# A change to a kernel

A Trainium2 kernel in raw Bass. Each change is traced through the code before it is run; then its result is given, and at the end why.

## The inputs

From the reference program:

~~~python
D_MODEL = 2048
BATCH = 1
SEQ = 256
DEPTH = 1
N_META = 16
GRID_W = 64
ROW_WIN = 8
COL_WIN = 16
NA_HEAD_DIM = 64
NA_WIDTH = D_MODEL // 2
NA_HEADS = NA_WIDTH // NA_HEAD_DIM
SSM_WIDTH = D_MODEL // 2
SSM_GROUP = 16
SSM_GROUPS = SSM_WIDTH // SSM_GROUP
SSM_STATE = 64
DT_MIN = 1e-3
DT_MAX = 1e-1
D_FF = ((8 * D_MODEL // 3 + 255) // 256) * 256
CONV_W = 3
RMS_EPS = 1e-6
IN_SPLITS = [NA_WIDTH, 2 * NA_WIDTH, 3 * NA_WIDTH, 3 * NA_WIDTH + SSM_WIDTH,
             3 * NA_WIDTH + SSM_WIDTH + D_MODEL]
IN_COLS = 3 * NA_WIDTH + SSM_WIDTH + 2 * D_MODEL
kernel_name = "hybrid_natten_s5_convffn_encoder"
_drawn_inputs = setup_inputs
def setup_inputs(seed: int = 0) -> dict:
    key = jax.random.key(seed)
    ks = jax.random.split(key, 24)
    f32 = jnp.float32
    G, N, C = SSM_GROUPS, SSM_STATE, SSM_GROUP
    def nrm(k, shape, scale):
        return jax.random.normal(k, shape, f32) * scale
    n_idx = jnp.arange(N, dtype=f32)
    lam_re = -0.5 + 0.01 * jax.random.normal(ks[5], (DEPTH, 2, G, N), f32)
    lam_im = math.pi * n_idx + 0.01 * jax.random.normal(ks[6], (DEPTH, 2, G, N), f32)
    log_step = jax.random.uniform(ks[7], (DEPTH, 2, G), f32, math.log(DT_MIN), math.log(DT_MAX))
    b_scale = (2.0 * C) ** -0.5
    c_scale = (2.0 * N) ** -0.5
    return {
        "x": nrm(ks[0], (BATCH, SEQ, D_MODEL), 1.0),
        "meta_tokens": nrm(ks[1], (N_META, D_MODEL), 1.0),
        "norm1_g": 1.0 + nrm(ks[2], (DEPTH, D_MODEL), 0.02),
        "w_in": nrm(ks[3], (DEPTH, D_MODEL, IN_COLS), D_MODEL ** -0.5),
        "na_rpb": nrm(ks[4], (DEPTH, NA_HEADS, 2 * ROW_WIN - 1, 2 * COL_WIN - 1), 0.02),
        "ssm_lam_re": lam_re,
        "ssm_lam_im": lam_im,
        "ssm_log_step": log_step,
        "ssm_b_re": nrm(ks[8], (DEPTH, 2, G, N, C), b_scale),
        "ssm_b_im": nrm(ks[9], (DEPTH, 2, G, N, C), b_scale),
        "ssm_c_re": nrm(ks[10], (DEPTH, 2, G, C, N), c_scale),
        "ssm_c_im": nrm(ks[11], (DEPTH, 2, G, C, N), c_scale),
        "ssm_d": nrm(ks[12], (DEPTH, SSM_WIDTH), 1.0),
        "w_glu": nrm(ks[13], (DEPTH, SSM_WIDTH, SSM_WIDTH), SSM_WIDTH ** -0.5),
        "w_proj_na": nrm(ks[14], (DEPTH, NA_WIDTH, D_MODEL), NA_WIDTH ** -0.5),
        "w_proj_ssm": nrm(ks[15], (DEPTH, SSM_WIDTH, D_MODEL), SSM_WIDTH ** -0.5),
        "w_out": nrm(ks[16], (DEPTH, D_MODEL, D_MODEL), D_MODEL ** -0.5),
        "norm2_g": 1.0 + nrm(ks[17], (DEPTH, D_MODEL), 0.02),
        "w_up": nrm(ks[18], (DEPTH, D_MODEL, 2 * D_FF), D_MODEL ** -0.5),
        "conv_w": nrm(ks[19], (DEPTH, CONV_W, D_FF), CONV_W ** -0.5),
        "conv_b": nrm(ks[20], (DEPTH, D_FF), 0.01),
        "w_down": nrm(ks[21], (DEPTH, D_FF, D_MODEL), D_FF ** -0.5),
        "final_g": 1.0 + nrm(ks[22], (D_MODEL,), 0.02),
    }
def setup_inputs(seed=0):
    import zlib
    import numpy as np
    out = dict(_drawn_inputs(seed))
    spreads = {}
    factors = {'norm1_g': 8.0,
     'na_rpb': 23.808,
     'ssm_lam_re': 64.0,
     'ssm_lam_im': 27.286,
     'ssm_log_step': 25.911,
     'ssm_b_re': 39.76,
     'ssm_b_im': 39.432,
     'ssm_c_re': 39.392,
     'ssm_c_im': 39.568,
     'norm2_g': 3.647,
     'conv_b': 23.946,
     'final_g': 7.971}
    for name, (base, spread) in spreads.items():
        noise = np.random.default_rng([zlib.crc32(name.encode()), seed]).standard_normal(out[name].shape)
        drawn = base * np.exp(spread * noise) if base else spread * noise
        out[name] = __import__('jax').numpy.asarray(drawn.astype(out[name].dtype))
    for name, factor in factors.items():
        out[name] = (out[name] * factor).astype(out[name].dtype)
    return out
~~~

## The kernel

This version passes the check below. Parts that the changes do not touch are left out, as marked.

~~~python
import math
from contextlib import ExitStack
import numpy as np
import concourse.bass as bass
from concourse import mybir
D_MODEL = 2048
SEQ = 256
N_META = 16
GRID_W = 64
ROW_WIN = 8
COL_WIN = 16
DH = 64
HEADS = (D_MODEL // 2) // DH
HALF = D_MODEL // 2
GROUP = 16
GROUPS = HALF // GROUP
# ... lines 17 to 22 stand in the diff
LIVE = N_META - 2
NL = L - LIVE
KT = D_MODEL // P
KH = HALF // P
FT = D_FF // P
DEPTH = 4
UNIT = 1024
CB = 256
UKT = UNIT // CB
CHUNK = 4
NCH = L // CHUNK
PAIRS = GROUPS // 2
# ... lines 35 to 49 left out
def encoder_block(nc, x, meta, norm1_g, w_in, rpb, lam_re, lam_im, log_step, b_re, b_im, c_re, c_im,
                  ssm_d, w_glu, w_proj_na, w_proj_ssm, w_out, norm2_g, w_up, conv_w, conv_b, w_down,
                  final_g, out):
    F = mybir.dt.float32
    R = mybir.dt.float32r
# ... lines 55 to 57 left out
    ds = bass.ds
# ... lines 59 to 65 left out
    with ctx:
# ... lines 67 to 81 left out
        vm = nc.alloc_sbuf_tensor_at("v_meta", [N_META, KH, P], F, offset=o_tr)
# ... lines 83 to 95 left out
        X = at("scan_states", 0, [P, NCH + 1, 2 * DIRS, PAIRS])
# ... lines 97 to 103 left out
        stg = at("qkv_stage", o_u + 8704, [P, 2, 2, L])
        vst = at("v_stage", o_u + 8704 + 4352, [P, 3, CB])
# ... lines 106 to 109 left out
        CC = at("c_slots", o_p + 12288, [P, DIRS * PAIRS, 3, GROUP])
# ... lines 111 to 137 left out
        qm = at("q_meta", o_r + 21504, [P, KH, 2])
        km = at("k_meta", o_r + 21568, [P, KH, N_META])
# ... lines 140 to 144 left out
        S = at("scores", o_a + 13472, [P, 2, 2, L])
# ... lines 146 to 163 left out
        ps = ctx.enter_context(nc.psum_tensor("ps", [P, 8, 512], F))
# ... lines 165 to 169 left out
        s_used = sem("unit_consumed")
# ... lines 171 to 175 left out
        s_sq_used = sem("square_tile_summed")
# ... lines 177 to 180 left out
        s_nl = sem("norm_lo_made")
# ... lines 182 to 190 left out
        s_u = sem("u_chunks_ready")
        s_kev = sem("qkv_block_copied")
        s_kst = sem("qk_stored")
        s_vtd = sem("v_block_copied")
        s_vtp = sem("v_transposed")
        s_vcp = sem("v_copied")
        s_vst = sem("v_stored")
# ... lines 198 to 220 left out
        s_nm = sem("row_max_ready")
        s_e = sem("exp_made")
        s_p = sem("probs_ready")
        s_ptps = sem("probs_transposed")
        s_ptsb = sem("probs_copied")
        s_pv = sem("pv_summed")
        s_ah = sem("attn_hi_made")
        s_al = sem("attn_lo_made")
# ... lines 229 to 236 left out
        s_g = sem("gates_made")
# ... lines 238 to 241 left out
        s_mx = sem("mix_made")
        s_mh = sem("mix_hi_made")
        s_ml = sem("mix_lo_made")
        s_h1 = sem("h1_block_added")
        s_c = sem("conv_started")
        s_cd = sem("conv_made")
        s_ge = sem("hidden_gelu_made")
        s_fm = sem("hidden_made")
        s_fh = sem("hidden_hi_made")
        s_fl = sem("hidden_lo_made")
# ... lines 252 to 257 left out
        U_U, U_K, U_V, U_Q, U_G = 0, 16, 32, 48, 64
# ... lines 259 to 264 left out
        ITERS_IN = 2
# ... lines 266 to 270 left out
        def _(sp):
            sp.dma_start(xtok[0:N_META, 0, :], meta).then_inc(s_x, 16)
            sp.dma_start(xtok[N_META:P, 0, :], x[0, 0:P - N_META, :]).then_inc(s_x, 16)
            sp.dma_start(xtok[:, 1, :], x[0, P - N_META:2 * P - N_META, :]).then_inc(s_x, 16)
            sp.dma_start(xtok[0:N_META, 2, :], x[0, 2 * P - N_META:SEQ, :]).then_inc(s_x, 16)
            def load(base_u, k, src):
                if isinstance(base_u, int) and base_u + k < DEPTH:
                    pass
                else:
                    sp.wait_ge(s_lo, base_u + (k - DEPTH + 1))
                dst = slot(raw, k)
                if len(src.shape) == 3:
                    dst = dst.rearrange("p (t c) -> p t c", t=src.shape[1])
                sp.dma_start(dst, src).then_inc(s_raw[k % DEPTH], 16)
# ... lines 285 to 288 left out
            sp.wait_ge(s_xt, KT)
            sp.dma_start(xT_d, x0T[:, :, :].rearrange("p k t -> p (k t)")).then_inc(s_spill, 16)
            with sp.Fori(1, ITERS_IN) as i:
                load_in(U_U, 3 * HALF, i)
            sp.wait_ge(s_pad2, 16)
# ... lines 294 to 296 left out
            for first, col0 in ((U_K, HALF), (U_V, 2 * HALF), (U_Q, 0)):
                with sp.Fori(0, ITERS_IN) as i:
                    load_in(first, col0, i)
            load_in(U_G, 4 * HALF, 0, range(4))
            sp.wait_ge(s_pad3, 16 * GRID_W)
            sp.wait_ge(s_kst, 16 * 16)
            sp.wait_ge(s_vst, 16 * 8)
            sp.wait_ge(s_ysb, PAIRS)
# ... lines 305 to 314 stand in the diff
                                 v_d[0:2 * P, ds(b * P, P)].rearrange("(k p) c -> p k c", p=P)).then_inc(s_qkv[j], 16)
                    sp.dma_start(vs[0:N_META, j, 2, :], v_d[2 * P:L, ds(b * P, P)]).then_inc(s_qkv[j], 16)
                    for hh in range(2):
                        for r in range(QROWS):
                            row = b * (2 * DROWS) + (hh * DROWS + GRID_ROWS - 1 - QROWS - r)
                            sp.dma_start(bi[GRID_W * r:GRID_W * (r + 1), 2 * j + hh, :, :], skew_d[:, ds(row, EWIN), :])\
# ... lines 321 to 330 left out
            sp.wait_ge(s_used, U_PROJ)
            sp.wait_ge(s_spill, 16)
            sp.dma_start(xT[:, :, :].rearrange("p k t -> p (k t)"), xT_d).then_inc(s_xre, 16)
# ... lines 334 to 361 left out
        def norm_lo(pool, which, n):
            with pool.Fori(0, KT // DEPTH) as i:
                for k in range(DEPTH):
                    pool.wait_ge(s_nh, DEPTH * i + (KT * which + k + 1))
                    pool.tensor_tensor(hnl[:, ds(DEPTH * i + k, 1), 0:n].rearrange("p k n -> p (k n)"), tr[:, k, 0:n],
                                       hnh[:, ds(DEPTH * i + k, 1), 0:n].rearrange("p k n -> p (k n)").bitcast(F),
                                       ALU.subtract).then_inc(s_nl, 1)
# ... lines 369 to 383 left out
        def g_make(eng, pair, sl, d, t1, t2):
# ... lines 385 to 394 left out
            eng.tensor_tensor(b, pi.to_broadcast(full), c1.to_broadcast(full), ALU.mult)
            eng.drain()
# ... lines 397 to 402 stand in the diff
            pool.memset(padt[:, :], 0.0)
            pool.drain()
# ... lines 405 to 423 left out
            pool.wait_ge(s_pad1, 16)
            pool.dma_start(pad_d[:, GRID_W - COL_WIN:GRID_W - COL_WIN + RPB_COLS].rearrange("(h d) c -> h d c", h=HEADS),
# ... lines 426 to 432 stand in the diff
                                   stg[:, k, m, 0:n]).then_inc(s_kst, 16)
            def k_or_q(first, blocks_before, dst):
                with pool.Fori(0, ITERS_IN) as i:
# ... lines 436 to 449 stand in the diff
                    pool.dma_start(v_d[2 * P:L, ds(col, CB)], vst[0:N_META, 2, :]).then_inc(s_vst, 16)
            k_or_q(U_Q, 4, q_d)
            pool.wait_ge(s_pd, 1)
            pool.memset(Bm[:, :, :, :, :], 0.0)
            def w_bwd(p, k):
                pool.wait_ge(s_wtp, p + (k - 1)) if not (isinstance(p, int) and p + k < 2) else None
# ... lines 456 to 489 left out
            norm_lo(pool, 1, NL)
            split_loop(pool, lo_unit, U_UP, FT // 4, 16)
# ... lines 492 to 497 stand in the diff
            act.dma_start(drow[:, 0, :], ssm_d[0].rearrange("(q c) -> q c", q=PAIRS)).then_inc(s_par, 16)
            for n, g in enumerate((norm1_g[0], norm2_g[0], final_g)):
                act.dma_start(grow[n * KT:(n + 1) * KT, :], g.rearrange("(k p) -> k p", p=P)).then_inc(s_par, 16)
            for n in range(3):
                act.dma_start(crow[n % 2 * FT:(n % 2 + 1) * FT, n // 2, :],
                              conv_w[0, n].rearrange("(k p) -> k p", p=P)).then_inc(s_par, 16)
            act.dma_start(crow[FT:2 * FT, 1, :], conv_b[0].rearrange("(k p) -> k p", p=P)).then_inc(s_par, 16)
# ... lines 505 to 508 left out
            for r, c in enumerate((c_re, c_im)):
                for d in range(DIRS):
                    act.dma_start(cnat[:, d, :, r, :],
                                  c[0, d].rearrange("(k g) c n -> (g c) k n", k=KH)).then_inc(s_par, 16)
            for k in range(DEPTH):
                hi_unit(act, 0, k)
            def norm_squares(which, lo, n):
                src = xT if which else x0T
                with act.Fori(0, KT // 2) as i:
# ... lines 518 to 524 stand in the diff
                act.activation(rstd[:, 0:n], rstd[:, 0:n], ACT.Sqrt).then_inc(s_sd, 1)
            def norm_hi(which, n):
                with act.Fori(0, KT // DEPTH) as i:
                    for k in range(DEPTH):
                        act.wait_ge(s_nt, DEPTH * i + (KT * which + k + 1))
# ... lines 530 to 541 left out
            for d in range(DIRS):
                for q in range(2):
                    n = 2 * d + q
                    act.wait_ge(s_ctp, n + 1)
                    for h in range(2):
                        hs = slice(64 * h, 64 * h + 64)
                        for sl, part, sign in ((0, 0, 1.0), (1, 1, -1.0), (2, 0, -1.0)):
                            src = ps[64 * part:64 * part + 64, 4 + n % 2, :].rearrange("p (q g c) -> p q g c", g=2, c=GROUP)
                            last = act.activation(CC[hs, d * PAIRS + 16 * q:d * PAIRS + 16 * (q + 1), sl, :],
                                                  src[:, :, h, :], ACT.Copy, scale=sign)
                    last.then_inc(s_ccp, 1)
# ... lines 553 to 567 left out
            def tm_copy(p, k):
# ... lines 569 to 571 left out
                for j in range(CHUNK):
                    lo = (CHUNK - 1 - j) * 2 * GROUP
                    last = act.activation(Tm[32 * j:32 * j + 32, k % 2, :], ps[0:32, 4 + k % 2, lo:lo + P], ACT.Copy)
                last.then_inc(s_tm, 1)
# ... lines 576 to 580 left out
            act.wait_ge(s_ysb, PAIRS)
            act.activation(yT[:, :, LIVE:L], yT[:, :, LIVE:L], ACT.Gelu_apprx_tanh).then_inc(s_yg, 1)
# ... lines 583 to 604 stand in the diff
                att_exp(i, 0)
# ... lines 606 to 617 left out
            act.activation(ptm[:, :], ps[0:N_META, 2, 0:2 * HEADS], ACT.Copy).then_inc(s_m6, 1)
# ... lines 619 to 621 left out
            with act.Fori(0, 8) as i:
                for k in range(2):
                    for n in range(4):
                        hi_unit(act, (U_G + DEPTH) + 8 * i, 4 * k + n)
                    act.wait_ge(s_used, 8 * i + (U_G + 4 * (k + 1)))
                    for m in range(2):
                        last = act.activation(gates[:, ds(4 * i + (2 * k + m), 1), :].rearrange("p k n -> p (k n)"),
                                              ps[:, 2 * k + m, 0:NL], ACT.Sigmoid)
                    last.then_inc(s_g, 1)
            for q in range(2):
                for n in range(4):
                    hi_unit(act, U_GLU + DEPTH, 4 * q + n)
                act.wait_ge(s_used, U_GLU + 4 * (q + 1))
                if q:
                    act.wait_ge(s_z, 4)
                for m in range(4):
                    act.activation(gt[:, m, :], ps[:, 4 * q + m, 0:NL], ACT.Sigmoid).then_inc(s_sg, 1)
# ... lines 639 to 641 left out
            with act.Fori(0, 4) as i:
                for k in range(2):
# ... lines 644 to 654 stand in the diff
                for k in range(2):
                    for n in range(4):
# ... lines 657 to 663 stand in the diff
                                       scale=cvw[:, ds(f + FT, 1)], bias=cvw[:, ds(f + 3 * FT, 1)]).then_inc(s_c, 1)
# ... lines 665 to 676 stand in the diff
            act.wait_ge(s_h2, 1)
# ... lines 678 to 683 stand in the diff
            for j in range(1, CHUNK):
                last = dve.tensor_copy(drow[:, j, :], drow[:, 0, :])
            last.then_inc(s_rows, 1)
            for k in range(KT):
# ... lines 688 to 695 left out
            def norm(which, lo, n):
                dve.wait_ge(s_ss, which + 1)
                dve.tensor_scalar(rstd[:, 0:n], ps[:, 6, 0:n], 1.0 / D_MODEL, EPS, ALU.mult, ALU.add).then_inc(s_var, 1)
                dve.wait_ge(s_sd, which + 1)
                dve.reciprocal(rstd[:, 0:n], rstd[:, 0:n])
                dve.drain()
                src = xT if which else x0T
# ... lines 703 to 710 stand in the diff
                                op0=ALU.mult, op1=ALU.mult).then_inc(s_nt, 1)
# ... lines 712 to 804 left out
            dve.nop().then_inc(s_pd, 1)
            dve.wait_ge(s_spill, 16)
            with dve.Fori(0, ITERS_IN) as i:
                for k in range(2):
                    dve.wait_ge(s_used, 8 * i + (U_U + 4 * (k + 1)))
                    for m in range(2):
                        for b in range(PB):
                            for j in range(CHUNK):
                                src = ps[32 * b:32 * b + 32, 2 * k + m, 0:L].rearrange("p (c j) -> p j c", j=CHUNK)
                                pair = i * (4 * PB) + ((2 * k + m) * PB + b)
# ... lines 815 to 858 stand in the diff
                    dve.wait_ge(s_wtp, p + (k - 1))
                w_make(dve, p + k, k % 2, 0, t1v, t2v).then_inc(s_wd, 1)
                dve.drain()
            def s_copy(p, k):
                dve.wait_ge(s_sps, p + (k + 1))
                dst = X[:, 1:NCH + 1, :, ds(p + k, 1)].rearrange("p c r q -> p (r q) c")
                src = ps[:, 6 + k % 2, 0:4 * NCH].rearrange("p (r c) -> p r c", c=NCH)
                dve.tensor_copy(dst[:, 0:2, :], src[:, 0:2, :])
                dve.tensor_copy(dst[:, 2:4, :], src[:, 2:4, ::-1]).then_inc(s_ssb, 1)
# ... lines 868 to 891 left out
            dve.nop().then_inc(s_scan, 1)
# ... lines 893 to 897 left out
            def y_copy(p, i, k):
                dve.wait_ge(s_yps, p + (k + 1))
                b = k % PB
                for j in range(CHUNK):
                    js = slice(32 * j, 32 * j + 32)
                    dst = yT[32 * b:32 * b + 32, ds(i, 1), :].rearrange("p a (c j) -> p j (a c)", j=CHUNK)[:, j, :]
                    last = dve.scalar_tensor_tensor(
                        out=dst, in0=U[js, ds(p + k, 1), :].rearrange("p a c -> p (a c)"), scalar=drep[js, ds(p + k, 1)],
                        in1=ps[js, 6 + k % 2, 0:NCH], op0=ALU.mult, op1=ALU.add)
                last.then_inc(s_ysb, 1)
# ... lines 908 to 919 left out
            dve.tensor_tensor(ygl[:, :, :], yT[:, :, LIVE:L], ygh[:, :, :].bitcast(F), ALU.subtract).then_inc(s_ygl, 1)
            def att_scores(i, k):
# ... lines 922 to 930 stand in the diff
                    dve.scalar_tensor_tensor(
                        out=S[:, k % 2, t, N_META:L], in0=ps[:, bank + t, N_META:L], scalar=SCALE,
                        in1=bi[:, k, e0:e0 + GRID_ROWS, :].rearrange("p a b -> p (a b)"), op0=ALU.mult, op1=ALU.add)
                dve.tensor_scalar(S[:, k % 2, :, 0:N_META], ps[:, bank:bank + 2, 0:N_META], SCALE, None, ALU.mult)
# ... lines 935 to 937 left out
                dve.tensor_scalar(stat[:, k, 0, :], stat[:, k, 0, :], -1.0, None, ALU.mult).then_inc(s_nm, 1)
            def att_norm(i, k):
# ... lines 940 to 942 left out
                for t in range(2):
                    last = dve.tensor_scalar(S[:, k % 2, t, :], S[:, k % 2, t, :], stat[:, k, 1, t:t + 1], None, ALU.mult)
                last.then_inc(s_p, 1)
            def att_lo(i, j):
                dve.wait_ge(s_ah, 2 * i + (j + 1))
                dve.tensor_tensor(anl[:, ds(2 * i + j, 1), 2:NL].rearrange("p k n -> p (k n)"), ps[:, 6 + j, 0:SEQ],
                                  anh[:, ds(2 * i + j, 1), 2:NL].rearrange("p k n -> p (k n)").bitcast(F),
                                  ALU.subtract).then_inc(s_al, 1)
# ... lines 951 to 978 left out
            dve.tensor_tensor(anl[:, :, 0:2], ps[:, 3, 0:2 * KH].rearrange("p (b t) -> p b t", t=2),
                              anh[:, :, 0:2].bitcast(F), ALU.subtract).then_inc(s_al, 1)
            for n in range(KH):
# ... lines 982 to 984 left out
                dve.tensor_tensor(mt[:, n % 4, :], yT[:, n, LIVE:L], gt[:, n % 4, :], ALU.mult).then_inc(s_z, 1)
                if n % 4 == 3:
# ... lines 987 to 993 stand in the diff
                    dve.wait_ge(s_used, 8 * i + (U_PROJ + 4 * (k + 1)))
                    for m in range(2):
                        f = 4 * i + (2 * k + m)
                        dve.tensor_tensor(mt[:, 2 * k + m, :], ps[:, 4 * k + m, 0:NL],
                                          gates[:, ds(f, 1), :].rearrange("p k n -> p (k n)"), ALU.mult)
                        dve.tensor_tensor(gt[:, 2 * k + m, :], ps[:, 4 * k + 2 + m, 0:NL],
                                          gates[:, ds(f + KT, 1), :].rearrange("p k n -> p (k n)"), ALU.mult)
                    dve.drain()
                    for m in range(2):
                        dve.tensor_tensor(mt[:, 2 * k + m, :], mt[:, 2 * k + m, :], gt[:, 2 * k + m, :], ALU.add).then_inc(s_mx, 1)
# ... lines 1004 to 1010 left out
            with dve.Fori(0, 4) as i:
                for k in range(2):
                    dve.wait_ge(s_used, 8 * i + (U_OUT + 4 * (k + 1)))
                    for m in range(2):
                        h = xT[:, ds(4 * i + (2 * k + m), 1), LIVE:L].rearrange("p k n -> p (k n)")
                        last = dve.tensor_tensor(h, h, ps[:, 2 * k + m, 0:NL], ALU.add)
                    last.then_inc(s_h1, 1)
            norm(1, LIVE, NL)
            with dve.Fori(0, FT // 4) as i:
                for k in range(2):
                    for m in range(2):
# ... lines 1022 to 1024 left out
                        dve.scalar_tensor_tensor(out=c, in0=ps[:, 4 * k + m, 1:NL - 1], scalar=cvw[:, ds(f, 1)], in1=c,
                                                 op0=ALU.mult, op1=ALU.add)
                        dve.drain()
                        dve.scalar_tensor_tensor(out=cv[:, k, m, 0:SEQ - 1], in0=ps[:, 4 * k + m, 3:NL],
                                                 scalar=cvw[:, ds(f + 2 * FT, 1)], in1=cv[:, k, m, 0:SEQ - 1],
# ... lines 1030 to 1036 stand in the diff
                        f = 4 * i + (2 * k + m)
                        dve.wait_ge(s_fh, f + 1)
                        dve.tensor_tensor(al[:, ds(f, 1), :].rearrange("p k n -> p (k n)"), ge[:, k, m, :],
                                          ah[:, ds(f, 1), :].rearrange("p k n -> p (k n)").bitcast(F),
                                          ALU.subtract).then_inc(s_fl, 1)
            dve.wait_ge(s_used, U_END)
            for m in range(0, KT, 2):
                h = xT[:, m:m + 2, N_META:L]
                last = dve.tensor_tensor(h, h, ps[:, m // 2, :].rearrange("p (a b) -> p a b", a=2), ALU.add)
            last.then_inc(s_h2, 1)
            norm(2, N_META, SEQ)
            for k in range(KT):
# ... lines 1049 to 1053 left out
                if k % DEPTH == DEPTH - 1:
                    n = k // DEPTH
                    dve.wait_ge(s_ot, n + 1)
                    for t in range(2):
                        last = dve.tensor_copy(otok[:, t, 512 * n:512 * (n + 1)], ps[:, 2 * (n % 2) + t, :])
                    dve.drain()
# ... lines 1060 to 1065 stand in the diff
                for q in range(units):
                    k = k0 + q
                    pe.wait_ge(s_lo, base_u + (k + 1))
                    for m in range(2):
                        for t in range(UKT):
                            kt = q * UKT + t
                            cols = slice(t * CB + m * P, t * CB + (m + 1) * P)
# ... lines 1073 to 1076 left out
                    ins.then_inc(s_used, 1)
            pe.wait_ge(s_x, 64)
            pe.wait_ge(s_const, 2)
            for k in range(KT):
# ... lines 1081 to 1085 left out
                nc.tensor.transpose(ps[:, k % 4, 2 * P:L], xtok[0:N_META, 2, cs], ident[0:N_META, 0:N_META]).then_inc(s_xtp, 1)
# ... lines 1087 to 1095 left out
            def norm_sums(which, n):
                for k in range(KT):
# ... lines 1098 to 1104 stand in the diff
                d, q = n // 2, n % 2
                if n >= 2:
                    pe.wait_ge(s_ccp, n - 1)
                for b in range(4):
# ... lines 1109 to 1134 stand in the diff
                                                        stg[:, k, m, t * P:(t + 1) * P], ident[:, :])
                                ins = nc.tensor.transpose(ps[0:N_META, 5 + 2 * k, m * P:(m + 1) * P],
                                                          stg[:, k, m, 2 * P:L], ident[:, :])
                            ins.then_inc(s_vtp, 1)
# ... lines 1139 to 1205 left out
            def scores(i, k):
                j, hh = k // 2, k % 2
# ... lines 1208 to 1225 stand in the diff
                                            S[:, k % 2, t, c * P:(c + 1) * P], ident[:, :])
                    ins = nc.tensor.transpose(ps[0:N_META, 2 * (k % 2) + t, L:L + P], S[:, k % 2, t, 2 * P:L], ident[:, :])
# ... lines 1228 to 1236 stand in the diff
                mm(o, vs[:, j, 1, hs], PT[:, k % 2, SEQ:2 * SEQ], start=False, stop=False)
                mm(o, vs[0:N_META, j, 2, hs], PT2[:, k % 2, :], start=False, stop=True).then_inc(s_pv, 1)
            with pe.Fori(0, HEADS // 4) as i:
# ... lines 1240 to 1246 left out
                scores(i, 3)
                probs_t(i, 2)
# ... lines 1249 to 1255 stand in the diff
                ins = mm(ps[0:2, hh, b * N_META:(b + 1) * N_META], qm[hs, b, :], km[hs, b, :], start=True, stop=True)
            ins.then_inc(s_m1, 1)
            pe.wait_ge(s_m4, 1)
            for h in range(HEADS):
                b, hh = h // 2, h % 2
                ins = nc.tensor.transpose(ps[0:N_META, 2, 2 * h:2 * h + 2], sm[:, hh, b, :], ident[0:2, 0:2])
            ins.then_inc(s_m5, 1)
            pe.wait_ge(s_m6, 1)
            for h in range(HEADS):
                b, hh = h // 2, h % 2
# ... lines 1266 to 1296 stand in the diff
                pe.wait_ge(s_lo, base_u + (k + 1))
                xh = ah[:, kt, :] if isinstance(kt, int) else ah[:, ds(kt, 1), :].rearrange("p k n -> p (k n)")
                xl = al[:, kt, :] if isinstance(kt, int) else al[:, ds(kt, 1), :].rearrange("p k n -> p (k n)")
                for m in range(8):
                    g = 8 * (k % 2) + m
                    o = ps[:, g // 2, (g % 2) * SEQ:(g % 2 + 1) * SEQ]
                    cols = slice(m * P, (m + 1) * P)
                    mm(o, slot(whi, k)[:, cols], xh, start=first and g % 2 == 0, stop=False, skip_group_check=True)
# ... lines 1305 to 1311 stand in the diff
                for k in range(4):
                    down(U_DOWN + 4 * i, 2 * i + k // 2, k, False, False)
            for k in range(4):
                down(U_END - 4, FT - 2 + k // 2, k, False, k >= 2)
            norm_sums(2, SEQ)
            for n in range(KT // DEPTH):
                if n >= 2:
                    pe.wait_ge(s_oc, n - 1)
                for k in range(DEPTH):
                    pe.wait_ge(s_nt, 2 * KT + DEPTH * n + k + 1)
# ... lines 1322 to 1343 left out
~~~

## The check

Each version is built for the chip and then run in the instruction-level simulator with its race detector on. The run must end, and the outputs must be finite and agree with the reference within bounds. A version can fail by a data race, a semaphore race, a deadlock, NaN or inf, wrong values, a read of memory that it has not written, or a refusal by the build. The simulator fills memory that was never written with NaN and refuses most reads of bytes that still belong to an earlier tile. The race detector takes semaphore waits and drains, with what follows from them, as order. Queue order serves between TensorE's matmuls and transposes, except in the row-tile case below; on another engine it does not order a compute instruction's write after an earlier compute instruction's read, whatever the distance. It also counts as data races, when nothing orders them, two engines on one PSUM bank and 32-partition quadrant, reads included; two matmuls from different row tiles of one tiling mode into one bank and quadrant; and two Pool instructions in which different Q7 cores both read or both write the same 16 partitions, the cores being counted from each operand's start partition. A wait on an engine's compute instruction covers its earlier compute instructions. Most reads of SBUF or PSUM bytes last written under another tensor's name are refused, padding included.

## Change 1, to the kernel above

~~~diff
--- before.py
+++ after.py
@@ -17,6 +17,7 @@
 STATE = 64
 D_FF = ((8 * D_MODEL // 3 + 255) // 256) * 256
 EPS = 1e-6
+SEED = 3
 DIRS = 2
 P = 128
 L = N_META + SEQ
@@ -305,10 +306,7 @@
             with sp.Fori(0, KH // 2) as i:
                 for j in range(2):
                     b = 2 * i + j
-                    free = 4 * i + (2 * j - 2)
-                    if j == 1:
-                        sp.wait_ge(s_pv, 4 * i)
-                    sp.wait_ge(s_pv, 4 * i)
+                    sp.wait_ge(s_pv, 4 * i + (2 * j - 2 + SEED))
                     sp.dma_start(qs[:, j, :], q_d[ds(b, 1), :, :].rearrange("b p t -> p (b t)")).then_inc(s_qkv[j], 16)
                     sp.dma_start(ks[:, j, :], k_d[ds(b, 1), :, :].rearrange("b p t -> p (b t)")).then_inc(s_qkv[j], 16)
                     sp.dma_start(vs[:, j, 0:2, :],
@@ -397,6 +395,7 @@
             return eng.tensor_tensor(Gn[:, sl, d, :, :], t1[:, :, :], t2[:, :, :], ALU.add)
         @block.gpsimd
         def _(pool):
+            pool.sem_inc(s_nl, SEED)
             pool.memset(ones[:, :], 1.0).then_inc(s_const, 1)
             pool.memset(ident[:, :], 0.0)
             pool.memset(mask[:, :], 0.0)
@@ -426,7 +425,7 @@
                            rpb[0, :, ROW_WIN - GRID_ROWS:ROW_WIN - GRID_ROWS + DROWS, :]).then_inc(s_pad2, 16)
             norm_lo(pool, 0, L)
             split_loop(pool, lo_unit, U_U, ITERS_IN, 8)
-            def store_block(i, k, first, dst):
+            def store_block(i, k, dst):
                 for m in range(2):
                     n = dst.shape[2]
                     pool.dma_start(dst[ds(4 * i + (2 * k + m), 1), :, :].rearrange("b p t -> p (b t)"),
@@ -436,14 +435,14 @@
                     for k in range(2):
                         for n in range(4):
                             lo_unit(pool, (first + DEPTH) + 8 * i, 4 * k + n)
-                        pool.wait_ge(s_kev, 2 * i + (blocks_before + k + 1))
-                        store_block(i, k, first, dst)
+                        pool.wait_ge(s_kev, 2 * i + (blocks_before + k + 1) + SEED)
+                        store_block(i, k, dst)
             k_or_q(U_K, 0, k_d)
             with pool.Fori(0, ITERS_IN) as i:
                 for k in range(8):
                     lo_unit(pool, (U_V + DEPTH) + 8 * i, k)
                 for k in range(2):
-                    pool.wait_ge(s_vcp, 2 * i + (k + 1))
+                    pool.wait_ge(s_vcp, 2 * i + (k + 1) + SEED)
                     col = i * (2 * CB) + k * CB
                     pool.dma_start(v_d[0:2 * P, ds(col, CB)].rearrange("(k p) c -> p k c", p=P),
                                    vst[:, 0:2, :]).then_inc(s_vst, 16)
@@ -492,6 +491,8 @@
             split_loop(pool, lo_unit, U_DOWN, FT // 2 - 1, 4)
         @block.scalar
         def _(act):
+            for seeded in (s_ptsb, s_g, s_ge):
+                act.sem_inc(seeded, SEED)
             act.dma_start(rows[:, 0, :], lam_re[0].rearrange("d (q g) n -> (d q) (g n)", g=2)).then_inc(s_par, 16)
             act.dma_start(rows[:, 1, :], lam_im[0].rearrange("d (q g) n -> (d q) (g n)", g=2)).then_inc(s_par, 16)
             act.dma_start(lst[:, 0:2], log_step[0].rearrange("d (q g) -> (d q) g", g=2)).then_inc(s_par, 16)
@@ -518,7 +519,7 @@
                     for k in range(2):
                         if which == 0:
                             act.wait_ge(s_xt, 2 * i + (k + 1))
-                        act.wait_ge(s_sq_used, 2 * i + (KT * which + k)) if which else act.wait_ge(s_sq_used, 2 * i)
+                        act.wait_ge(s_sq_used, 2 * i + (KT * which + k - 1 + SEED))
                         act.activation(sq[:, k, 0:n], src[:, ds(2 * i + k, 1), lo:lo + n].rearrange("p k n -> p (k n)"),
                                        ACT.Square).then_inc(s_sq, 1)
                 act.wait_ge(s_var, which + 1)
@@ -583,22 +584,22 @@
             act.drain()
             act.activation(ygh[:, :, :], yT[:, :, LIVE:L], ACT.Copy).then_inc(s_ygh, 1)
             def att_exp(i, k):
-                act.wait_ge(s_nm, 4 * i + (k + 1))
+                act.wait_ge(s_nm, 4 * i + (k + 1) + SEED)
                 for t in range(2):
                     last = act.activation(S[:, k % 2, t, :], S[:, k % 2, t, :], ACT.Exp,
                                           bias=stat[:, k, 0, t:t + 1], accum_out=stat[:, k, 1, t:t + 1])
                 last.then_inc(s_e, 1)
             def att_pt(i, k):
-                act.wait_ge(s_ptps, 4 * i + (k + 1))
+                act.wait_ge(s_ptps, 4 * i + (k + 1) + SEED)
                 if k < 2:
-                    act.wait_ge(s_pv, 4 * i)
+                    act.wait_ge(s_pv, 4 * i + SEED)
                 else:
-                    act.wait_ge(s_pv, 4 * i + (k - 1))
+                    act.wait_ge(s_pv, 4 * i + (k - 1) + SEED)
                 act.activation(PT[:, k % 2, :], ps[:, 4 + k % 2, :], ACT.Copy)
                 two = ps[0:N_META, 2 * (k % 2):2 * (k % 2) + 2, L:L + P]
                 act.activation(PT2[:, k % 2, :].rearrange("p (t q) -> p t q", t=2), two, ACT.Copy).then_inc(s_ptsb, 1)
             def att_hi(i, j):
-                act.wait_ge(s_pv, 4 * i + 2 * (j + 1))
+                act.wait_ge(s_pv, 4 * i + 2 * (j + 1) + SEED)
                 act.activation(anh[:, ds(2 * i + j, 1), 2:NL].rearrange("p k n -> p (k n)"), ps[:, 6 + j, 0:SEQ],
                                ACT.Copy).then_inc(s_ah, 1)
             with act.Fori(0, HEADS // 4) as i:
@@ -644,11 +645,11 @@
                     for n in range(4):
                         hi_unit(act, (U_PROJ + DEPTH) + 8 * i, 4 * k + n)
                     for m in range(2):
-                        act.wait_ge(s_mx, 4 * i + (2 * k + m + 1))
+                        act.wait_ge(s_mx, 4 * i + (2 * k + m + 1) + SEED)
                         act.activation(hnh[:, ds(4 * i + (2 * k + m), 1), 0:NL].rearrange("p k n -> p (k n)"),
                                        mt[:, 2 * k + m, :], ACT.Copy).then_inc(s_mh, 1)
             split_loop(act, hi_unit, U_OUT, 4, 8)
-            act.wait_ge(s_h1, KT // 2)
+            act.wait_ge(s_h1, KT // 2 + SEED)
             norm_squares(1, LIVE, NL)
             norm_hi(1, NL)
             with act.Fori(0, FT // 4) as i:
@@ -657,7 +658,7 @@
                         hi_unit(act, (U_UP + DEPTH) + 16 * i, 8 * k + n)
                     act.wait_ge(s_used, 16 * i + (U_UP + 8 * k + 4))
                     if k == 0:
-                        act.wait_ge(s_ge, 4 * i)
+                        act.wait_ge(s_ge, 4 * i + SEED)
                     for m in range(2):
                         f = 4 * i + (2 * k + m)
                         act.activation(cv[:, k, m, :], ps[:, 4 * k + m, 2:NL], ACT.Identity,
@@ -665,12 +666,12 @@
                     for n in range(4, 8):
                         hi_unit(act, (U_UP + DEPTH) + 16 * i, 8 * k + n)
                     if k == 0:
-                        act.wait_ge(s_fl, 4 * i)
+                        act.wait_ge(s_fl, 4 * i + SEED)
                     for m in range(2):
                         act.wait_ge(s_cd, 4 * i + (2 * k + m + 1))
                         act.activation(ge[:, k, m, :], cv[:, k, m, :], ACT.Gelu_apprx_tanh).then_inc(s_ge, 1)
                     for m in range(2):
-                        act.wait_ge(s_fm, 4 * i + (2 * k + m + 1))
+                        act.wait_ge(s_fm, 4 * i + (2 * k + m + 1) + SEED)
                         act.activation(ah[:, ds(4 * i + (2 * k + m), 1), :].rearrange("p k n -> p (k n)"),
                                        ge[:, k, m, :], ACT.Copy).then_inc(s_fh, 1)
             split_loop(act, hi_unit, U_DOWN, FT // 2 - 1, 4)
@@ -678,6 +679,8 @@
             norm_squares(2, N_META, SEQ)
         @block.vector
         def _(dve):
+            for seeded in (s_nm, s_al, s_mx, s_h1, s_fm, s_fl, s_u, s_kev, s_vtd, s_vcp):
+                dve.sem_inc(seeded, SEED)
             dve.wait_ge(s_par, 16 * 19)
             dve.tensor_copy(rows[:, 2, :].rearrange("p (g n) -> p g n", g=2),
                             lst[:, 0:2].unsqueeze(2).to_broadcast([DIRS * PAIRS, 2, STATE]))
@@ -703,8 +706,7 @@
                 if which < 2:
                     with dve.Fori(0, KT // DEPTH) as i:
                         for k in range(DEPTH):
-                            if which or True:
-                                dve.wait_ge(s_nl, DEPTH * i + KT * which)
+                            dve.wait_ge(s_nl, DEPTH * i + (KT * which + SEED))
                             dve.scalar_tensor_tensor(
                                 out=tr[:, k, 0:n], in0=src[:, ds(DEPTH * i + k, 1), lo:lo + n].rearrange("p k n -> p (k n)"),
                                 scalar=gains[:, ds(DEPTH * i + (KT * which + k), 1)], in1=rstd[:, 0:n],
@@ -815,44 +817,41 @@
                                 last = dve.tensor_copy(U[32 * j:32 * j + 32, ds(pair, 1), :].rearrange("p a c -> p (a c)"),
                                                        src[:, j, :])
                     last.then_inc(s_u, 1)
-            def qkv(first, before, lo, n, stored, what):
-                with dve.Fori(0, ITERS_IN) as i:
+            def qkv_blocks(first, n, what, i):
+                for k in range(2):
+                    dve.wait_ge(s_used, 8 * i + (first + 4 * (k + 1)))
+                    if what == "v":
+                        dve.wait_ge(s_kst, 128)
+                        dve.wait_ge(s_vtp, 2 * i + SEED)
+                    elif what == "q":
+                        dve.wait_ge(s_vtp, 4 + SEED)
+                        dve.wait_ge(s_kst, 64 * i + 128)
+                    elif not isinstance(i, int):
+                        dve.wait_ge(s_kst, 64 * i)
+                    for m in range(2):
+                        dve.tensor_copy(stg[:, k, m, 0:n], ps[:, 2 * k + m, 0:n])
+                        tile = ds(4 * i + (2 * k + m), 1)
+                        if what == "k":
+                            dve.tensor_copy(km[:, tile, :].rearrange("p a b -> p (a b)"), ps[:, 2 * k + m, 0:N_META])
+                        if what == "q":
+                            dve.tensor_copy(qm[:, tile, :].rearrange("p a b -> p (a b)"), ps[:, 2 * k + m, 0:2])
+                    dve.drain()
+                    dve.nop().then_inc(s_vtd if what == "v" else s_kev, 1)
+                if what == "v":
                     for k in range(2):
-                        dve.wait_ge(s_used, 8 * i + (first + 4 * (k + 1)))
-                        if what == "k":
-                            dve.wait_ge(s_kst, 64 * i)
-                        elif what == "v":
-                            dve.wait_ge(s_kst, 128)
-                            dve.wait_ge(s_vtp, 2 * i)
-                        else:
-                            dve.wait_ge(s_vtp, 4)
-                            dve.wait_ge(s_kst, 64 * i + 128)
-                        for m in range(2):
-                            last = dve.tensor_copy(stg[:, k, m, 0:n], ps[:, 2 * k + m, 0:n])
-                            if what == "k":
-                                dve.tensor_copy(km[:, ds(4 * i + (2 * k + m), 1), :].rearrange("p a b -> p (a b)"),
-                                                ps[:, 2 * k + m, 0:N_META])
-                            if what == "q":
-                                dve.tensor_copy(qm[:, ds(4 * i + (2 * k + m), 1), :].rearrange("p a b -> p (a b)"),
-                                                ps[:, 2 * k + m, 0:2])
+                        dve.wait_ge(s_vtp, 2 * i + (k + 1 + SEED))
+                        if k or not isinstance(i, int):
+                            dve.wait_ge(s_vst, 64 * i + 32 * k)
+                        dve.tensor_copy(vst[:, 0:2, :], ps[:, 4 + 2 * k, :].rearrange("p (a b) -> p a b", a=2))
+                        dve.tensor_copy(vst[0:N_META, 2, :], ps[0:N_META, 5 + 2 * k, 0:CB])
+                        dve.tensor_copy(vm[:, ds(4 * i + 2 * k, 2), :].rearrange("p a b -> p (a b)"),
+                                        ps[0:N_META, 4 + 2 * k, 0:CB])
                         dve.drain()
-                        dve.nop().then_inc(s_kev if what != "v" else s_vtd, 1)
-                    if what == "v":
-                        for k in range(2):
-                            dve.wait_ge(s_vtp, 2 * i + (k + 1))
-                            if k:
-                                dve.wait_ge(s_vst, 64 * i + 32)
-                            else:
-                                dve.wait_ge(s_vst, 64 * i)
-                            dve.tensor_copy(vst[:, 0:2, :], ps[:, 4 + 2 * k, :].rearrange("p (a b) -> p a b", a=2))
-                            dve.tensor_copy(vst[0:N_META, 2, :], ps[0:N_META, 5 + 2 * k, 0:CB])
-                            dve.tensor_copy(vm[:, ds(4 * i + 2 * k, 2), :].rearrange("p a b -> p (a b)"),
-                                            ps[0:N_META, 4 + 2 * k, 0:CB])
-                            dve.drain()
-                            dve.nop().then_inc(s_vcp, 1)
-            qkv(U_K, 0, 0, L, None, "k")
-            qkv(U_V, 4, 0, L, None, "v")
-            qkv(U_Q, 8, LIVE, NL, None, "q")
+                        dve.nop().then_inc(s_vcp, 1)
+            for first, n, what in ((U_K, L, "k"), (U_V, L, "v"), (U_Q, NL, "q")):
+                qkv_blocks(first, n, what, 0)
+                with dve.Fori(1, ITERS_IN) as i:
+                    qkv_blocks(first, n, what, i)
             dve.memset(X[:, 0, :, :], 0.0)
             def w_fwd(p, k):
                 if not (isinstance(p, int) and p + k < 2):
@@ -922,9 +921,9 @@
                 dve.wait_ge(s_qk, 4 * i + (k + 1))
                 dve.wait_ge(s_bm, 4 * i + (k + 1))
                 if k < 2:
-                    dve.wait_ge(s_ptps, 4 * i)
+                    dve.wait_ge(s_ptps, 4 * i + SEED)
                 else:
-                    dve.wait_ge(s_ptps, 4 * i + (k - 1))
+                    dve.wait_ge(s_ptps, 4 * i + (k - 1) + SEED)
                 bank = 2 * (k % 2)
                 for t in range(2):
                     e0 = QROWS * (1 - t)
@@ -987,7 +986,7 @@
                     for m in range(n - 3, n + 1):
                         dve.wait_ge(s_zh, m + 1)
                         dve.tensor_tensor(zl[:, m, :], mt[:, m % 4, :], zh[:, m, :].bitcast(F), ALU.subtract).then_inc(s_zl, 1)
-            dve.wait_ge(s_g, 16)
+            dve.wait_ge(s_g, 16 + SEED)
             dve.wait_ge(s_zl, KH)
             with dve.Fori(0, 4) as i:
                 for k in range(2):
@@ -1030,7 +1029,7 @@
                                                  op0=ALU.mult, op1=ALU.add).then_inc(s_cd, 1)
                     dve.wait_ge(s_used, 16 * i + (U_UP + 8 * (k + 1)))
                     for m in range(2):
-                        dve.wait_ge(s_ge, 4 * i + (2 * k + m + 1))
+                        dve.wait_ge(s_ge, 4 * i + (2 * k + m + 1) + SEED)
                         dve.tensor_tensor(ge[:, k, m, :], ge[:, k, m, :], ps[:, 4 * k + 2 + m, 0:SEQ], ALU.mult)\
                            .then_inc(s_fm, 1)
                     for m in range(2):
@@ -1060,6 +1059,8 @@
                     dve.nop().then_inc(s_oc, 1)
         @block.tensor
         def _(pe):
+            for seeded in (s_pv, s_sq_used, s_vtp, s_ptps):
+                pe.sem_inc(seeded, SEED)
             mm = nc.tensor.matmul
             def product(base_u, k0, units, xh, xl, lo, n, banks, kt0=0, last_unit=True):
                 kts = units * UKT
@@ -1098,7 +1099,7 @@
                     pe.wait_ge(s_sq, KT * which + k + 1)
                     ins = mm(ps[:, 6, 0:n], ones[:, :], sq[:, k % 2, 0:n], start=k == 0, stop=k == KT - 1)
                     ins.then_inc(s_sq_used, 1)
-                pe.wait_ge(s_sq_used, KT * (which + 1))
+                pe.wait_ge(s_sq_used, KT * (which + 1) + SEED)
                 pe.nop().then_inc(s_ss, 1)
             norm_sums(0, L)
             for n in range(4):
@@ -1109,26 +1110,26 @@
                     ins = nc.tensor.transpose(ps[:, 4 + n % 2, b * P:(b + 1) * P],
                                               cnat[:, d, 4 * q + b, :, :].rearrange("p r n -> p (r n)"), ident[:, :])
                 ins.then_inc(s_ctp, 1)
-            pe.wait_ge(s_nl, KT)
+            pe.wait_ge(s_nl, KT + SEED)
             for first, lo, n, name in ((U_U, 0, L, "u"), (U_K, 0, L, "k"), (U_V, 0, L, "v"), (U_Q, LIVE, NL, "q")):
                 with pe.Fori(0, ITERS_IN) as i:
                     for k in range(2):
                         if name == "u":
-                            pe.wait_ge(s_u, 2 * i)
+                            pe.wait_ge(s_u, 2 * i + SEED)
                         elif name == "k":
-                            pe.wait_ge(s_u, 4)
-                            pe.wait_ge(s_kev, 2 * i)
+                            pe.wait_ge(s_u, 4 + SEED)
+                            pe.wait_ge(s_kev, 2 * i + SEED)
                         elif name == "v":
-                            pe.wait_ge(s_kev, 4)
-                            pe.wait_ge(s_vtd, 2 * i)
+                            pe.wait_ge(s_kev, 4 + SEED)
+                            pe.wait_ge(s_vtd, 2 * i + SEED)
                         else:
-                            pe.wait_ge(s_vtd, 4)
-                            pe.wait_ge(s_kev, 2 * i + 4)
+                            pe.wait_ge(s_vtd, 4 + SEED)
+                            pe.wait_ge(s_kev, 2 * i + 4 + SEED)
                         product(first + 8 * i, 4 * k, 4, hnh, hnl, lo, n, (2 * k, 2 * k + 1))
                     if name == "v":
                         for k in range(2):
-                            pe.wait_ge(s_vtd, 2 * i + (k + 1))
-                            pe.wait_ge(s_vcp, 2 * i)
+                            pe.wait_ge(s_vtd, 2 * i + (k + 1) + SEED)
+                            pe.wait_ge(s_vcp, 2 * i + SEED)
                             for m in range(2):
                                 for t in range(2):
                                     nc.tensor.transpose(ps[:, 4 + 2 * k, t * CB + m * P:t * CB + (m + 1) * P],
@@ -1208,18 +1209,18 @@
                 if hh == 0:
                     pe.wait_ge(s_qkv[j], 64 * i + 64)
                 if k < 2:
-                    pe.wait_ge(s_nm, 4 * i)
-                    pe.wait_ge(s_ptsb, 4 * i)
+                    pe.wait_ge(s_nm, 4 * i + SEED)
+                    pe.wait_ge(s_ptsb, 4 * i + SEED)
                 else:
-                    pe.wait_ge(s_nm, 4 * i + (k - 1))
-                    pe.wait_ge(s_ptsb, 4 * i + (k - 1))
+                    pe.wait_ge(s_nm, 4 * i + (k - 1) + SEED)
+                    pe.wait_ge(s_ptsb, 4 * i + (k - 1) + SEED)
                 hs = slice(DH * hh, DH * (hh + 1))
                 for t in range(2):
                     ins = mm(ps[:, 2 * hh + t, 0:L], qs[hs, j, 2 + t * P:2 + (t + 1) * P], ks[hs, j, :], start=True, stop=True)
                 ins.then_inc(s_qk, 1)
             def probs_t(i, k):
                 pe.wait_ge(s_p, 4 * i + (k + 1))
-                pe.wait_ge(s_ptsb, 4 * i + (k - 1)) if k >= 2 else pe.wait_ge(s_ptsb, 4 * i)
+                pe.wait_ge(s_ptsb, 4 * i + (k - 1) + SEED) if k >= 2 else pe.wait_ge(s_ptsb, 4 * i + SEED)
                 for t in range(2):
                     for c in range(2):
                         nc.tensor.transpose(ps[:, 4 + k % 2, c * SEQ + t * P:c * SEQ + (t + 1) * P],
@@ -1228,9 +1229,9 @@
                 ins.then_inc(s_ptps, 1)
             def values(i, k):
                 j, hh = k // 2, k % 2
-                pe.wait_ge(s_ptsb, 4 * i + (k + 1))
+                pe.wait_ge(s_ptsb, 4 * i + (k + 1) + SEED)
                 if hh == 0:
-                    pe.wait_ge(s_al, 2 * i)
+                    pe.wait_ge(s_al, 2 * i + SEED)
                 hs = slice(DH * hh, DH * (hh + 1))
                 o = ps[hs, 6 + j, 0:SEQ]
                 mm(o, vs[:, j, 0, hs], PT[:, k % 2, 0:SEQ], start=True, stop=False)
@@ -1249,7 +1250,7 @@
                 values(i, 2)
                 probs_t(i, 3)
                 values(i, 3)
-            pe.wait_ge(s_ptsb, HEADS)
+            pe.wait_ge(s_ptsb, HEADS + SEED)
             for h in range(HEADS):
                 b, hh = h // 2, h % 2
                 hs = slice(DH * hh, DH * (hh + 1))
@@ -1266,31 +1267,31 @@
                 hs = slice(DH * hh, DH * (hh + 1))
                 ins = mm(ps[hs, 3, 2 * b:2 * b + 2], vm[:, b, hs], ptm[:, 2 * h:2 * h + 2], start=True, stop=True)
             ins.then_inc(s_m7, 1)
-            pe.wait_ge(s_al, KH + 1)
+            pe.wait_ge(s_al, KH + 1 + SEED)
             with pe.Fori(0, 8) as i:
                 for k in range(2):
-                    pe.wait_ge(s_g, 2 * i)
+                    pe.wait_ge(s_g, 2 * i + SEED)
                     product(U_G + 8 * i, 4 * k, 4, hnh, hnl, LIVE, NL, (2 * k, 2 * k + 1))
-            pe.wait_ge(s_g, 16)
+            pe.wait_ge(s_g, 16 + SEED)
             pe.wait_ge(s_ygl, 1)
             for k in range(4):
                 product(U_GLU, 2 * k, 2, ygh, ygl, 0, NL, (2 * k, 2 * k + 1))
             pe.wait_ge(s_zl, KH)
             with pe.Fori(0, 4) as i:
                 for k in range(2):
-                    pe.wait_ge(s_mx, 4 * i)
+                    pe.wait_ge(s_mx, 4 * i + SEED)
                     product(U_PROJ + 8 * i, 4 * k, 2, anh, anl, 0, NL, (4 * k, 4 * k + 1))
                     product(U_PROJ + 8 * i, 4 * k + 2, 2, zh, zl, 0, NL, (4 * k + 2, 4 * k + 3))
             pe.wait_ge(s_ml, KT)
             with pe.Fori(0, 4) as i:
                 for k in range(2):
-                    pe.wait_ge(s_h1, 2 * i)
+                    pe.wait_ge(s_h1, 2 * i + SEED)
                     product(U_OUT + 8 * i, 4 * k, 4, hnh, hnl, 0, NL, (2 * k, 2 * k + 1))
             norm_sums(1, NL)
-            pe.wait_ge(s_nl, 2 * KT)
+            pe.wait_ge(s_nl, 2 * KT + SEED)
             with pe.Fori(0, FT // 4) as i:
                 for k in range(2):
-                    pe.wait_ge(s_fm, 4 * i)
+                    pe.wait_ge(s_fm, 4 * i + SEED)
                     product(U_UP + 16 * i, 8 * k, 4, hnh, hnl, 0, NL, (4 * k, 4 * k + 1))
                     product(U_UP + 16 * i, 8 * k + 4, 4, hnh, hnl, 2, SEQ, (4 * k + 2, 4 * k + 3))
             def down(base_u, kt, k, first, final):
@@ -1305,7 +1306,7 @@
                     mm(o, slot(whi, k)[:, cols], xl, start=False, stop=False, skip_group_check=True)
                     ins = mm(o, slot(wlo, k)[:, cols], xh, start=False, stop=final, skip_group_check=True)
                 ins.then_inc(s_used, 1)
-            pe.wait_ge(s_fl, FT)
+            pe.wait_ge(s_fl, FT + SEED)
             for k in range(4):
                 down(U_DOWN, k // 2, k, k < 2, False)
             with pe.Fori(1, FT // 2 - 1) as i:
~~~

### Trace

**Step 1. The hunks in order.**
- `SEED = 3`: a new constant.
- SP attention loop: one `s_pv` wait at `4 * i + (2 * j - 2 + SEED)` replaces one or two at `4 * i`. It guards `qs`, `ks`, `vs` and `bi`.
- Pool: seeds `s_nl`. `store_block` loses `first`. `s_kev` and `s_vcp` waits are shifted.
- ACT: seeds `s_ptsb`, `s_g`, `s_ge`. The `s_sq_used` wait for `sq` gets a new threshold. Waits on `s_nm`, `s_ptps`, `s_pv`, `s_mx`, `s_h1`, `s_ge`, `s_fl`, `s_fm` are shifted.
- DVE: seeds ten semaphores. `s_nl`, `s_vtp`, `s_ptps`, `s_g`, `s_ge` waits are shifted. `qkv` becomes `qkv_blocks` with trip 0 peeled (`stg`, `vst`, `km`, `qm`, `vm`).
- PE: seeds `s_pv`, `s_sq_used`, `s_vtp`, `s_ptps`. Its waits on seeded semaphores are shifted.

**Step 2. Does each seed come from the engine that does the counting?** A seed from another engine could let different increments meet one wait.
- Pool increments `s_nl` in `norm_lo`.
- ACT increments `s_ptsb` in `att_pt`, `s_g` after the gates, and `s_ge` after Gelu.
- DVE increments `s_nm`, `s_al`, `s_mx`, `s_h1`, `s_fm`, `s_fl`, `s_u`, and by nop after a drain `s_kev`, `s_vtd`, `s_vcp`.
- PE increments `s_pv`, `s_sq_used`, `s_vtp`, `s_ptps`.

Each `sem_inc` stands first in its engine's stream, ahead of every wait there. So a value of 3 + n means the seed plus the first n increments of one stream. No seeded semaphore has a printed DMA increment, so the multiple-of-16 rule is not touched.

**Step 3. Is `sem_inc(sem, 3)` accepted?** The Trainium skill gives compute increments as 1 and does not mention a standalone add of 3. The method appears nowhere else in the printed code. Nothing printed shows a refusal; this remains a small uncertainty of the build.

**Step 4. Is a printed wait left unshifted?**
- `s_nl`: DVE `DEPTH*i + (KT*which + SEED)`; PE `KT + SEED` and `2*KT + SEED`.
- `s_pv`: SP, `att_pt` in both arms, `att_hi`.
- `s_ptps`: `att_pt` and both arms of `att_scores`. `s_ptsb`: `scores`, `probs_t` in both arms, `values`, and `HEADS + SEED`.
- `s_nm`: `att_exp` and `scores` in both arms. `s_al`: `values` and `KH + 1 + SEED`; DVE makes 8 in `att_lo` plus 1, so 9 + 3 agrees.
- `s_g`: 8 trips of 2 give 16, waited as 16 + 3 by PE and DVE. `s_h1`: 4 trips of 2 give 8, waited as `KT // 2 + SEED`, 11.
- `s_ge`, `s_fm`, `s_fl`, `s_mx`, `s_u`, `s_kev`, `s_vtd`, `s_vcp`: every printed wait carries SEED.

`s_kst`, `s_vst`, `s_e`, `s_p`, `s_ah`, `s_cd`, `s_fh` are unseeded and their waits carry no SEED. Left-out lines could hold another wait on a seeded name; none is shown.

**Step 5. The `sq` ring.** The wait is `2*i + (KT*which + k - 1 + SEED)`. Tile t = 2i + k goes into `sq[:, k]`, last read by tile t − 2, whose matmul raises the net count to t − 1.
- which 0, i = 0, k = 0: raw 2, met by the seed 3. k = 1: raw 3, also met. Neither slot has an earlier reader.
- i = 1, k = 0: raw 4, net 1; tile 0 has been used. k = 1: net 2; tile 1 has been used.
- i = 7, k = 1: t = 15, net 14; tile 13 has been used.
- which 1, first tile: net 15; that covers tile 14, the last reader of slot 0. The next tile needs net 16, covering tile 15 in slot 1.

The threshold is exact. PE's closing wait `KT*(which+1) + SEED` counts all tiles. No hang: tile t needs only matmul t − 2.

**Step 6. The SP attention prefetch.** Is `j = 0` freed too early? The old code waited for net `4*i`; the new one waits for net 4i − 2.
- i = 0: raw 1 and raw 3, both met by PE's seed, and nothing has read the slots in this loop yet.
- i = 1, j = 0: raw 5, net 2. `values(0, 0)` and `values(0, 1)` are done, and those are the two with `j = k // 2 = 0`.
- i = 1, j = 1: raw 7, net 4, so `values(0, 3)` is done.
- i = 3: net 10 and 12, the same pattern.

`qs` and `ks` of j = 0 are read by `scores(i-1, 0)` and `(i-1, 1)`, and `vs` by `values`. The second `values` depends on `s_ptsb`, hence on probabilities made from those scores; these readers precede the increment.

`bi[:, 0]` and `bi[:, 1]` are read on DVE by `att_scores(i-1, 0)` and `(i-1, 1)`. From there the chain is `s_nm` to `att_exp`, `s_e` to `att_norm`, `s_p` to `probs_t`, `s_ptps` to `att_pt`, `s_ptsb` to `values`, `s_pv` to SP. The writes at `2 * j + hh` touch only entries 0 and 1 for j = 0.

**Step 7. Can early DMA increments meet an older wait?** `s_qkv[j]` is one semaphore per slot with four transfers of 16, so 64 a trip, awaited as `64 * i + 64`. The trip-1 transfers for j = 0 follow `values(0, 1)`, which PE issues after its wait for 64; no two trips overlap on that semaphore. Slot 1 has its own. The `bi` increments and their consumer's wait are left out. If one semaphore served both j, trip i's j = 0 could mix with trip i−1's j = 1. The printed lines do not show that.

**Step 8. Peeled `qkv_blocks`.** With the int 0, K waits for nothing on `s_kst`; the old value was `64 * 0`. Trip 1 waits 64, the four stores of trip 0.

V: both trips wait `s_kst` 128. Then `s_vtp` net 0 and net 2 free `stg`. Copies wait net 1 and 2, then 3 and 4. `s_vst` goes: none, 32, 64, 96, with two DMAs per block. That matches the single `vst` buffer.

Q: `s_vtp` net 4, `s_kst` 128 then 192; the total of 256 meets SP's `16 * 16`.

Used thresholds at trip 0 are `first + 4` and `first + 8`, as before. Tiles are `ds(0..3, 1)` then `ds(4 + .., 1)`, covering all 8 of `km` and `qm`; `ds(4 * i + 2 * k, 2)` covers all 8 of `vm`. The drain before each nop remains. `store_block` has one printed caller and its argument list agrees.

**Step 9. Can a start deadlock?** PE's first seeded waits are `s_nl` at 19 and `s_u` at 3. DVE's first seeded wait in `norm`, `s_nl` at 3, is met by Pool's first instruction. Seeds depend on nothing, and net thresholds are equal to or below the old ones. No new cycle appears.

**Step 10. Weighing.** The riskiest new access is the earlier DMA into `qs`, `ks`, `vs` and `bi` of slot 0, closed by `sp.wait_ge(s_pv, 4 * i + (2 * j - 2 + SEED))` with the `values` chain. The residual risks are the unseen bias semaphore, unseen waits on seeded names, and acceptance of `sem_inc`. The forecast is a pass.

Verdict before the run: it passes the check (chance of passing: 84 in 100).

### Result

The version failed with a data race.

~~~text
RaceCondition: Single-core race (core 0)
WRITE(qkv_stage_71) without proper synchronization with prior op READ(qkv_stage_71) that updates qk_stored to 16, but this WRITE only waited on qk_stored >= 0. The prior op is SDMA packets on SWDGE queue 0 (qPoolDynamic) engines 0,1,2,3,4,5,6,7,8,9,10,11,12,13,14,15 (#2 on engine 0).
Prior Instruction I-1136 :  PL DMACopy out=[dt.float32@k_scratch_set:R[Pool_tmp_1134][[272, 128], [1, 272]], R64[Pool_bcreg1_lo:Pool_bcreg1_hi]] in=[dt.float32@qkv_stage_71_set:[[1088, 128], [1, 272]], R64[Pool_bcreg1_lo:Pool_bcreg1_hi]] queue=qPoolDynamic mode=Copy oob_is_err=True cce_op=AluOpType.bypass single_packet=False ant_dge_precooked=False  update:S[qk_stored]+=16
Current Instruction I-3794 : DVE TensorCopy wait:S[unit_consumed]>=28 out=[dt.float32@qkv_stage_71_set:[[1088, 128], [1, 272]]] in=[dt.float32@ps_set:[[4096, 128], [1, 272]]] 
~~~

## Trying a fix

DVE writes `stg[:, 0, 0, 0:272]` while Pool's store to `k_scratch` may still read it; the store takes `qk_stored` to 16, and the write waited for 0. Its wait on `unit_consumed` is 28 = 8*1 + U_K + 4, so this is K's trip 1, k = 0, which should wait for `64 * i` = 64. `Fori(1, ITERS_IN)` has one trip; the missing wait and the literal 28 make it likely that such a loop passes the plain int 1. The added test `elif not isinstance(i, int)` then drops the wait in trip 1 too. V's `if k or not isinstance(i, int)` drops `s_vst` 64 for `vst` alike. A repair must skip only trip 0, whatever type i has. Testing the value there keeps the peel.

~~~diff
--- before.py
+++ after.py
@@ -827,5 +827,5 @@
                         dve.wait_ge(s_vtp, 4 + SEED)
                         dve.wait_ge(s_kst, 64 * i + 128)
-                    elif not isinstance(i, int):
+                    elif not (isinstance(i, int) and i == 0):
                         dve.wait_ge(s_kst, 64 * i)
                     for m in range(2):
@@ -841,5 +841,5 @@
                     for k in range(2):
                         dve.wait_ge(s_vtp, 2 * i + (k + 1 + SEED))
-                        if k or not isinstance(i, int):
+                        if k or not (isinstance(i, int) and i == 0):
                             dve.wait_ge(s_vst, 64 * i + 32 * k)
                         dve.tensor_copy(vst[:, 0:2, :], ps[:, 4 + 2 * k, :].rearrange("p (a b) -> p a b", a=2))
~~~

K's trip 1 now waits for `s_kst` 64, the four stores of trip 0, and V's trip 1 for `s_vst` 64 before its first copy into `vst`. Both counts come from stores that need only trip 0, so no deadlock follows. Trip 0 still waits for nothing. What remains is a fault the first one hid: the earlier SP prefetch in attention, where the semaphore of the `bi` transfers is not printed, is the main risk. A pass is the likelier end. Chance of passing: 80 in 100.

The patched version passed the check.

The pass confirms that the lost `s_kst` wait explains the reported race. It does not prove the `vst` hunk, which no run tested alone; the patched version was not run on a chip. The patch cures the fault: only the peeled trip skips these waits, and the peel and the seeds stay. It gives up nothing that was safe. The forecast's "Trip 0 still waits for nothing" is false: K's still waits on `s_used`, and V's second block on `s_vst` 32. The pass also settles the type of the index: the old and the new test differ only for an int other than 0, so the one-trip loop passed the plain int 1. The fear for the SP prefetch rested on left-out lines and did not come true.

## Why change 1 failed

A DVE write over bytes that a DMA reads must follow that DMA's completion. The Trainium skill's page "DMA: Bandwidth & Descriptors" makes the full completion count the guarantee. `s_used` does not replace it, since issuing the store is not completing it. Before the change the wait for `64 * i` stood unconditionally in both trips. A chip could be harmed: stored K could hold later data. Not run.

The trace in hindsight. Step 8 went wrong: "Trip 1 waits 64, the four stores of trip 0." It assumed that the index of `Fori(1, ITERS_IN)` is not an int, and never tested `isinstance(i, int)` for that call. `ITERS_IN = 2` is printed, so one trip remains, a case where a loop may collapse to a constant. A guard on the index's type instead of its value should have raised suspicion.

The same step's "`s_vst` goes: none, 32, 64, 96" is false for the failing version, where the third is missing; that leaves `vst` open to a second race. The patched version has the wait. Step 9 looked only for waits that are too strong, and step 10 named the prefetch after `s_pv` as riskiest while passing over the peeled loop.

Step 9's "PE's first seeded waits are `s_nl` at 19 and `s_u` at 3" is also not exact: `norm_sums(0, L)` waits earlier for `s_sq_used` at `KT * (which + 1) + SEED`, which is 19. The slip did no harm, since PE's own matmuls meet that wait. Step 3's doubt is settled: the build accepted the seeds.

To carry over. When a loop is peeled and a wait is guarded by the Python type of the index, count the remaining trips: a one-trip `Fori` may hand over a plain int, and the guard then drops the wait on a trip that needs it.
